# A change to a kernel

A Trainium2 kernel in Tile for eight cores. Each change is traced through the code before it is run; then its result is given, and at the end why.

## The inputs

From the reference program:

~~~python
D_MODEL = 1024
BATCH = 1
SEQ = 2048
DEPTH = 1
D_PLE = 256
GRID_W = 64
D_NA = D_MODEL // 2
NA_HEADS = 8
NA_HEAD_DIM = D_NA // NA_HEADS
NA_WIN_H = 8
NA_WIN_W = 16
NA_QBLOCK_W = 16
NA_KBLOCK_W = 32
NA_BIAS_H = 2 * NA_WIN_H - 1
NA_BIAS_W = 2 * NA_WIN_W - 1
D_ML = D_MODEL - D_NA
ML_HEADS = 4
ML_HEAD_DIM = D_ML // ML_HEADS
ML_CONV = 5
ML_CHUNK = 128
N_GATES = 4 * ML_HEADS
D_IN = 3 * D_NA + 4 * D_ML + N_GATES
D_MIX = D_NA + D_ML
N_GROUPS = 4
EXPERTS_PER_GROUP = 8
N_EXPERTS = N_GROUPS * EXPERTS_PER_GROUP
TOP_K = 2
D_EXPERT = 512
MOE_BLOCK = 128
EPS = 1e-6
NEG_INF = -1e30
kernel_name = 'hybrid_na2d_mlstm_hmoe_encoder'
_drawn_inputs = setup_float32
def setup_float32(seed: int = 0) -> dict:
    key = jax.random.key(0)
    ks = jax.random.split(key, 26)
    f32 = jnp.float32
    def nrm(k, shape, scale):
        return jax.random.normal(k, shape, f32) * scale
    def gain(k, shape):
        return 1.0 + nrm(k, shape, 0.02)
    f_bias = jnp.linspace(3.0, 6.0, ML_HEADS, dtype=f32)
    b_gate = jnp.concatenate([
        nrm(ks[2], (DEPTH, ML_HEADS), 0.1),
        f_bias + nrm(ks[3], (DEPTH, ML_HEADS), 0.1),
        nrm(ks[4], (DEPTH, ML_HEADS), 0.1),
        f_bias + nrm(ks[5], (DEPTH, ML_HEADS), 0.1)], axis=-1)
    return {
        'x': nrm(ks[0], (BATCH, SEQ, D_MODEL), 1.0),
        'p': nrm(ks[1], (DEPTH, BATCH, SEQ, D_PLE), 1.0),
        'w_in': nrm(ks[6], (DEPTH, D_MODEL, D_IN), D_MODEL ** -0.5),
        'b_gate': b_gate,
        'conv_w': nrm(ks[7], (DEPTH, ML_CONV, 2 * D_ML), ML_CONV ** -0.5),
        'conv_b': nrm(ks[8], (DEPTH, 2 * D_ML), 0.02),
        'rpb': nrm(ks[9], (DEPTH, NA_HEADS, NA_BIAS_H, NA_BIAS_W), 0.1),
        'g_na': gain(ks[10], (DEPTH, D_NA)),
        'g_ml': gain(ks[11], (DEPTH, D_ML)),
        'w_out': nrm(ks[12], (DEPTH, D_MIX, D_MODEL), D_MIX ** -0.5),
        'g_mix': gain(ks[13], (DEPTH, D_MODEL)),
        'g_moe': gain(ks[14], (DEPTH, D_MODEL)),
        'w_route_group': nrm(ks[15], (DEPTH, D_MODEL, N_GROUPS), D_MODEL ** -0.5),
        'b_route_group': nrm(ks[16], (DEPTH, N_GROUPS), 0.01),
        'w_route_expert': nrm(ks[17], (DEPTH, D_MODEL, N_EXPERTS), D_MODEL ** -0.5),
        'b_route_expert': nrm(ks[18], (DEPTH, N_EXPERTS), 0.01),
        'w_exp_gate': nrm(ks[19], (DEPTH, N_EXPERTS, D_MODEL, D_EXPERT), D_MODEL ** -0.5),
        'w_exp_up': nrm(ks[20], (DEPTH, N_EXPERTS, D_MODEL, D_EXPERT), D_MODEL ** -0.5),
        'w_exp_down': nrm(ks[21], (DEPTH, N_EXPERTS, D_EXPERT, D_MODEL), D_EXPERT ** -0.5),
        'g_ple': gain(ks[22], (DEPTH, D_MODEL)),
        'w_ple': nrm(ks[23], (DEPTH, D_PLE, D_MODEL), D_PLE ** -0.5),
        'w_ple_gate': nrm(ks[24], (DEPTH, D_MODEL, D_MODEL), D_MODEL ** -0.5),
        'g_final': gain(ks[25], (D_MODEL,)),
    }
def setup_float32(seed=0):
    import zlib
    import numpy as np
    out = dict(_drawn_inputs(seed))
    spreads = {}
    factors = {'conv_b': 5.146,
     'g_na': 8.677,
     'g_ml': 16.028,
     'b_route_group': 29.642,
     'b_route_expert': 15.853,
     'g_ple': 64.0,
     'g_final': 7.855,
     'g_moe': 4.965}
    for name, (base, spread) in spreads.items():
        noise = np.random.default_rng([zlib.crc32(name.encode()), seed]).standard_normal(out[name].shape)
        drawn = base * np.exp(spread * noise) if base else spread * noise
        out[name] = jnp.asarray(drawn.astype(out[name].dtype))
    for name, factor in factors.items():
        out[name] = (out[name] * factor).astype(out[name].dtype)
    return out
def setup_inputs():
    return {k: jnp.asarray(v).astype(jnp.bfloat16) for k, v in setup_float32(0).items()}
~~~

## The kernel

This version passes the check below. Parts that the changes do not touch are left out, as marked.

~~~python
import math
from contextlib import ExitStack
import numpy as np
import ml_dtypes
import concourse.bass as bass
from concourse import mybir
from concourse.masks import make_identity
from concourse.kernels.custom_comms.mesh import tile_mesh_allgather_device, tile_mesh_einops_device, MESH_ALLTOALL_FLAT_PATTERN
dt = mybir.dt
AF = mybir.ActivationFunctionType
OP = mybir.AluOpType
AX = mybir.AxisListType
BF, F16, F32, F32R, I32 = dt.bfloat16, dt.float16, dt.float32, dt.float32r, dt.int32
NPBF = ml_dtypes.bfloat16
GRP = [list(range(8))]
EPS = 1e-6
BIG = 1e30
# ... lines 18 to 21 left out
NTM = 20
def input_shard_spec():
    return {}
def _np_consts():
    c = {}
    q = np.arange(128)
    qr, qc = q // 16, q % 16
    m = np.zeros((128, 9, 16, 32), np.float32)
    for rt, R in enumerate((0, 8, 24)):
        for ct, j in enumerate((0, 1, 3)):
            kr0 = KR0[R // 8]
            for n in range(16):
                for l in range(32):
                    kr, kc = kr0 + n, KB[j] + l
                    r, cc = R + qr, 16 * j + qc
                    rs = np.clip(r - 4, 0, 24)
                    cs = np.clip(cc - 8, 0, 48)
# ... lines 39 to 43 left out
    mk = np.stack([np.where(s <= l, 0.0, BIG), np.where(s >= l, 0.0, BIG)], 1)
# ... lines 45 to 48 left out
def kernel(tc, ins, outs, dbg=None):
    nc = tc.nc
    out = outs[0]
    consts = _np_consts()
    pid = nc.partition_id()
    head = pid // 2
    V, S, G, T = nc.vector, nc.scalar, nc.gpsimd, nc.tensor
    def dram(name, shape, d):
        return nc.dram_tensor(name, shape, d).ap()
# ... lines 58 to 64 stand in the diff
    utab = dram("utab", [23, 64], BF)
    es = ExitStack()
    with es:
        cst = es.enter_context(tc.tile_pool(name="cst", bufs=1))
        ps = es.enter_context(tc.psum_pool(name="ps", bufs=1))
        keep = es.enter_context(tc.tile_pool(name="keep", bufs=1))
        def big(d=F32, n=512):
            return ps.tile([128, n], d, name="pbig", tag="big", bufs=4)
        def ptr(d=BF, n=1024):
            return ps.tile([128, n], d, name="ptr", tag="tr", bufs=2)
        def psm(p, n, d=F32):
            return ps.tile([p, n], d, name="psm", tag="sm", bufs=2)
        def a2a(dst, src):
            tile_mesh_einops_device(tc, dst, src, rearrange=MESH_ALLTOALL_FLAT_PATTERN, replica_groups=GRP)
        def share(dst, src, **how):
            with tc.collective(replica_groups=GRP, shared_outs=[dst], sems=1) as cl:
                (recv,) = cl.sems
                n = cl.remote_dma_broadcast_einops(dst, src, remote_sem=recv, **how)
                cl.wait_inc(recv, n, acquire=[dst])
        x_in, w_in = ins["x"][0], ins["w_in"][0]
        mix = es.enter_context(ExitStack())
        A = mix.enter_context(tc.tile_pool(name="A", bufs=1))
        NA = mix.enter_context(tc.tile_pool(name="NA", bufs=1))
        GT = mix.enter_context(tc.tile_pool(name="GT", bufs=1))
        ow = ExitStack()
        OW = ow.enter_context(tc.tile_pool(name="OW", bufs=1, side="right"))
# ... lines 91 to 123 stand in the diff
        V.tensor_copy(idb[:], idf[:])
        idh = cst.tile([128, 128], F16, name="idh")
        V.tensor_copy(idh[:], idf[:])
        onesf = cst.tile([128, 128], F32, name="onesf")
        V.memset(onesf[:], 1.0)
        mhalf = cst.tile([128, 16], F32, name="mhalf")
        V.memset(mhalf[:], -0.5)
        iof = cst.tile([128, 128], F32, name="iof")
# ... lines 132 to 141 stand in the diff
        V.tensor_copy(cols[:], prw[:])
# ... lines 143 to 149 stand in the diff
                V.tensor_scalar(wA[:, k, :], wst[:, k, :], gmix[:, k:k + 1], None, OP.mult)
            else:
                S.activation(wA[:, k, :], wst[:, k, :], AF.Copy, scale=gmix[:, k:k + 1])
        qT = A.tile([64, 2048], F32R, name="qT")
        kT = A.tile([64, 2048], F32R, name="kT")
        vT = A.tile([128, 2048], F16, name="vT")
        vB = Z.tile([64, 8, 4, 128], F16, name="vB")
# ... lines 157 to 172 stand in the diff
                    xs = OW.tile([128, 512], F32, name="xs", tag="xs", bufs=1)
                    V.scalar_tensor_tensor(xs[:], own[:, h, q * 512:(q + 1) * 512], ors[:, h:h + 1], gmb[:, q * 512:(q + 1) * 512], OP.mult, OP.mult)
                    pt = ptr(F32, 512)
                    for k in range(4):
                        T.transpose(pt[:, k * 128:(k + 1) * 128], xs[:, k * 128:(k + 1) * 128], idf[:])
                    V.tensor_copy(ownT[:, q * 4:q * 4 + 4, h * 128:(h + 1) * 128], pt[:].rearrange("p (k t) -> p k t", k=4))
            pg = psm(16, 256)
# ... lines 180 to 200 left out
        def conv(blk):
            lo = blk * 512
            for a in range(2):
                pcv = big()
                for k in range(5):
                    T.matmul(pcv[:], cdg[:, a, k, :], zq[:, a, lo + k:lo + k + 512], start=k == 0, stop=k == 4)
                th2 = Z.tile([128, 512], F32, name="th2", tag="th2", bufs=2)
                S.activation(th2[:], pcv[:], AF.Tanh, scale=0.5, bias=cbh[:, a:a + 1])
                G.tensor_scalar(th2[:], th2[:], 1.0, None, OP.add)
                V.scalar_tensor_tensor((qml, kml)[a][:, lo:lo + 512], pcv[:], cw[:, a, 5:6], th2[:], OP.add, OP.mult)
        ms = Z.tile([128, 16], F32, name="ms")
        rs = Z.tile([128, 16], F32, name="rs")
# ... lines 213 to 219 stand in the diff
            nc.sync.dma_start(utab[4:19, 16:47], ins["rpb"][0][bass.ds(pid, 1)].rearrange("o a b -> (o a) b"))
# ... lines 221 to 227 stand in the diff
            for hf in range(2):
                pu = big()
                T.matmul(pu[:, 0:384], Jb[:], Ur[:, hf * 384:(hf + 1) * 384], start=True, stop=True)
                V.tensor_copy(U[:, hf * 8:hf * 8 + 8, :], pu[:, 0:384].rearrange("p (n l) -> p n l", n=8))
# ... lines 232 to 238 left out
        def vtiles(blk):
            for g in (2 * blk, 2 * blk + 1):
                pt = psm(128, 256, F16)
# ... lines 242 to 245 left out
        def na_group(R8, j):
# ... lines 247 to 260 left out
            pt = ptr(F16, 512)
# ... lines 262 to 264 left out
            PT = NA.tile([128, 512], F16, name="PT", tag="PT", bufs=2)
            V.tensor_copy(PT[:, :n], pt[:, :n])
            po = psm(128, 64)
            for t in range(nk):
                T.matmul(po[:], PT[:, t * 128:(t + 1) * 128], Vt[:, kr0 // 4 + t, j, :], start=t == 0, stop=t == nk - 1)
            os_ = NA.tile([128, 64], F32, name="os_", tag="os_", bufs=3)
# ... lines 271 to 277 stand in the diff
            for jj in range(4):
                j = blk * 4 + jj
                xt = xts[j]
                stats(xt[:], ms[:, j:j + 1])
                pt = ptr(BF, 1024)
                for k in range(8):
                    T.transpose(pt[:, k * 128:(k + 1) * 128], xt[:, k * 128:(k + 1) * 128], idb[:])
                dst = aT[:, :, jj * 128:(jj + 1) * 128]
                src = pt[:].rearrange("p (k t) -> p k t", k=8)
                if jj % 2:
                    S.copy(dst, src)
                else:
                    V.tensor_copy(dst, src)
# ... lines 291 to 297 stand in the diff
                dg = Z.tile([128, 128], F32, name="dg", tag="dg", bufs=2)
                V.tensor_scalar(dg[:], idf[:], rs[:, j:j + 1], None, OP.mult)
                T.matmul(prb[:, jj * 128:(jj + 1) * 128], onesf[:], dg[:], start=True, stop=True)
            rb = rbs[blk] = Z.tile([128, 512], F32, name="rb", tag="rb", bufs=2)
            S.copy(rb[:], prb[:])
        def zmm(blk):
            aT, rb = aTs[blk], rbs[blk]
            t0 = blk * 512
            for m in range(4):
                pz = big()
# ... lines 308 to 322 left out
        mlm = GT.tile([128, 1024], BF, name="mlm")
# ... lines 324 to 326 left out
        def ml_gates():
# ... lines 328 to 331 left out
            gv = gat_all.rearrange("r g (h l) -> r g h l", h=2)
            for d in range(2):
                for a, t in enumerate((GI, GF)):
# ... lines 335 to 341 stand in the diff
            S.activation(e1[:], e1[:], AF.Ln, bias=1.0)
            lf = GT.tile([48, 128], F32, name="lf")
            V.scalar_tensor_tensor(lf[:], GF[:], 0.0, e1[:], OP.min, OP.subtract)
            bb = GT.tile([48, 128], F32, name="bb")
            cc = GT.tile([48, 128], F32, name="cc")
# ... lines 347 to 396 left out
            V.tensor_tensor(ww[:, 2, :], col[:, 1, :], col[:, 2, :], OP.add)
            V.tensor_scalar(ww[:, 2, :], ww[:, 2, :], -1.0, math.log(4.0 * math.sqrt(128.0)), OP.mult, OP.add)
            V.tensor_copy(ww[:, 3, :], bc[:, 2, :])
# ... lines 400 to 410 stand in the diff
        P1 = es.enter_context(tc.tile_pool(name="P1", bufs=1, side="right"))
        Wg = P1.tile([128, 4, 8, 512], BF, name="Wg")
# ... lines 413 to 419 stand in the diff
        for j in range(4):
# ... lines 421 to 429 stand in the diff
        conv(1)
        zmm(3)
        vtiles(3)
        conv(2)
        conv(3)
# ... lines 435 to 443 stand in the diff
            Cp = B.tile([128, 2, 17, 65], F16, name="Cp")
            us = ExitStack()
            U_ = us.enter_context(tc.tile_pool(name="U_", bufs=1))
            V.memset(Va[:, :, 64:65], 1.0)
            kt = U_.tile([128, 16, 128], F16, name="kt")
            for g in range(4):
                pt = psm(128, 256, F16)
# ... lines 451 to 454 left out
                pt = ptr(F16, 512)
# ... lines 456 to 479 left out
            B2 = mix.enter_context(tc.tile_pool(name="B2", bufs=1))
# ... lines 481 to 513 left out
                na_group(2, j)
            ml_group(0)
# ... lines 516 to 523 stand in the diff
            V.reciprocal(dn[:], dn[:])
            for d in range(2):
# ... lines 526 to 619 stand in the diff
            G.iota(jtab[:, h], pattern=[[0, 4], [256, 8]], base=h * 128, channel_multiplier=1, allow_small_or_imprecise_dtypes=True)
        G.iota(gtab[:], pattern=[[1, 4], [0, 8]], base=1, channel_multiplier=0, allow_small_or_imprecise_dtypes=True)
# ... lines 622 to 632 stand in the diff
            hT = D.tile([128, 8, 128], F32, name="hT", tag="hT", bufs=2)
            for q in range(2):
                pt = ptr(F32, 512)
                for k in range(4):
                    T.transpose(pt[:, k * 128:(k + 1) * 128], h1[:, h, (q * 4 + k) * 128:(q * 4 + k + 1) * 128], idf[:])
                S.copy(hT[:, q * 4:q * 4 + 4, :].rearrange("p k t -> p (k t)"), pt[:])
# ... lines 639 to 647 left out
        def sc(name, n=1):
            return C.tile([128, 2, n], F32, name=name)
# ... lines 650 to 685 left out
        for h in range(2):
            for a in range(2):
                V.scalar_tensor_tensor(jk[:, h], lem[:, h], t8[:, h, a:a + 1], jtab[:, h, :], OP.is_equal, OP.mult, accum_out=jf[:, h, a:a + 1])
# ... lines 689 to 796 stand in the diff
            pt = ptr(BF, 1024)
            for k in range(8):
                T.transpose(pt[:, k * 128:(k + 1) * 128], X[:, k * 128:(k + 1) * 128], idb[:])
            V.tensor_copy(XT[:].rearrange("p k t -> p (k t)"), pt[:])
# ... lines 801 to 819 left out
        def moe_down(hT_, er, n, si, i):
            pq = big()
# ... lines 822 to 826 left out
            else:
                V.tensor_copy(Y[:], pq[:])
            w = G.indirect_dma_start(out=e_buf[n], out_offset=bass.IndirectOffsetOnAxis(ap=si, axis=0), in_=Y[:], in_offset=None, bounds_check=2047, oob_is_err=False)
            for o in scat[n]:
                tc.declare_no_dep(w.ins, o.ins, reason="slots hold distinct tokens")
            scat[n].append(w)
# ... lines 833 to 838 stand in the diff
            if i + 1 < NT_STATIC:
                XTs.append(moe_xt(Xs[i + 1]))
            if i + 3 < NT_STATIC:
                Xs.append(moe_in(ix[:, 0, i + 3:i + 4]))
            hids.append(moe_gu(XTs[i], er_of(tei[0:1, i:i + 1])))
# ... lines 844 to 857 left out
        for n in range(2):
            for i in range(NT_STATIC):
                moe_down(hTs[i], er_of(tei[0:1, i:i + 1]), n, ix[:, 1, i:i + 1], i)
# ... lines 861 to 896 stand in the diff
            share(every[:], ob[:], repeat="R p f -> S p R f")
            nc.sync.dma_start(out[0].rearrange("(r h p) f -> p h r f", h=2, p=128)[:, h], every[:])
~~~

## The check

Each version is built for the chip and then run in the instruction-level simulator with its race detector on. The run must end, and the outputs must be finite and agree with the reference within bounds. A version can fail by a data race, a semaphore race, a deadlock, NaN or inf, wrong values, a read of memory that it has not written, or a refusal by the build. The simulator fills memory that was never written with NaN and refuses most reads of bytes that still belong to an earlier tile. Tile gives a tile its slot at its first write; tiles of one tag take their slots in the order in which the code first writes them, while other ready work may be reordered; a deadlock over slots is found when the kernel is built.

## Change 1, to the kernel above

~~~diff
--- before.py
+++ after.py
@@ -58,7 +58,6 @@
     gat_all = dram("gat_all", [8, 16, 256], F32)
     na_snd = dram("na_snd", [8, 256, 64], F32)
     na_rcv = dram("na_rcv", [8, 256, 64], F32)
-    ml_rcv = dram("ml_rcv", [8, 128, 128], F32)
     t_all = dram("t_all", [2, 1024, 1024], BF)
     e_buf = [dram("e_buf%d" % n, [2048, 512], BF) for n in range(2)]
     e_rcv = [dram("e_rcv%d" % n, [2048, 512], BF) for n in range(2)]
@@ -91,33 +90,33 @@
         zs = mix.enter_context(ExitStack())
         Z = zs.enter_context(tc.tile_pool(name="Z", bufs=1))
         xts = {}
+        x_ld = {}
+        def after(dma, first, sync=False):
+            cls = mybir.DependencyClass.Sync if sync else mybir.DependencyClass.NoSync
+            tc.add_manual_dep(dma.ins, first.ins.name, mybir.DependencyInfo(cls, mybir.DependencyReason.DATA), reason="issue order")
         def load_x(j):
             xts[j] = Z.tile([128, 1024], BF, name="xt", tag="xt", bufs=4)
-            nc.sync.dma_start(xts[j][:], x_in[j * 128:(j + 1) * 128, :])
+            x_ld[j] = nc.sync.dma_start(xts[j][:], x_in[j * 128:(j + 1) * 128, :])
         load_x(0)
         load_x(1)
         wr = w_in.rearrange("(k p) e -> p k e", p=128)
         rows = cst.tile([20, 128], BF, name="rows")
-        nc.scalar.dma_start(rows[0:8], ins["g_mix"][0].rearrange("(k p) -> k p", p=128))
+        nc.sync.dma_start(rows[0:8], ins["g_mix"][0].rearrange("(k p) -> k p", p=128))
         wst = OW.tile([128, 8, 512], BF, name="wst")
         for a, (c0, st, n) in enumerate(((0, 64, 64), (512, 64, 64), (1536, 0, 128), (2048, 0, 128), (1024, 64, 64), (2560, 64, 64))):
             o = (0, 64, 128, 256, 384, 448)[a]
             off = pid * 64 + c0 if st else head * 128 + c0
-            eng = nc.sync if a % 2 else nc.scalar
-            eng.dma_start(wst[:, :, o:o + n], wr[:, :, bass.ds(off, n)])
+            nc.sync.dma_start(wst[:, :, o:o + n], wr[:, :, bass.ds(off, n)])
         for j in range(2, 4):
             load_x(j)
         for a in range(2):
             cs = slice(8 + 6 * a, 13 + 6 * a)
-            nc.scalar.dma_start(rows[cs], ins["conv_w"][0][:, bass.ds(head * 128 + 512 * a, 128)])
-            nc.scalar.dma_start(rows[13 + 6 * a:14 + 6 * a], ins["conv_b"][0][bass.ds(head * 128 + 512 * a, 128)].rearrange("(o c) -> o c", o=1))
+            nc.sync.dma_start(rows[cs], ins["conv_w"][0][:, bass.ds(head * 128 + 512 * a, 128)])
+            nc.sync.dma_start(rows[13 + 6 * a:14 + 6 * a], ins["conv_b"][0][bass.ds(head * 128 + 512 * a, 128)].rearrange("(o c) -> o c", o=1))
         own = keep.tile([128, 2, 1024], BF, name="own")
-        nc.scalar.dma_start(own[:], x_in[bass.ds(pid * 256, 256), :].rearrange("(a p) d -> p a d", p=128))
+        nc.sync.dma_start(own[:], x_in[bass.ds(pid * 256, 256), :].rearrange("(a p) d -> p a d", p=128))
         sig_o = keep.tile([128, 2, 512], F32, name="sig_o")
-        bg16 = cst.tile([16, 1], BF, name="bg16")
-        nc.scalar.dma_start(bg16[:], ins["b_gate"][0].rearrange("(p o) -> p o", o=1))
         wO = OW.tile([128, 8, 528], F32R, name="wO")
-        nc.gpsimd.dma_start(wO[:], wr[:, :, 3072:3600])
         idf = cst.tile([128, 128], F32, name="idf")
         make_identity(nc, idf[:])
         idb = cst.tile([128, 128], BF, name="idb")
@@ -132,10 +131,8 @@
         G.iota(iof[:], pattern=[[1, 128]], base=0, channel_multiplier=0, allow_small_or_imprecise_dtypes=True)
         tokid = cst.tile([128, 16], F32, name="tokid")
         G.iota(tokid[:], pattern=[[128, 16]], base=1, channel_multiplier=1, allow_small_or_imprecise_dtypes=True)
-        def rsqrt_mean(dst, src, n, cols):
-            t = cst.tile([128, 16], F32, name="rsq_t", tag="rsq_t", bufs=4)
-            V.tensor_scalar(t[:, :cols], src, 1.0 / n, EPS, OP.mult, OP.add)
-            G.tensor_tensor(dst, t[:, :cols], mhalf[:, :cols], OP.pow)
+        def rsqrt_eps(dst, src):
+            G.tensor_scalar(dst, src, EPS, -0.5, OP.add, OP.pow)
         cols = cst.tile([128, 20], F32, name="cols")
         prw = psm(128, 20, BF)
         T.transpose(prw[:], rows[:], idb[0:20, 0:20])
@@ -143,7 +140,7 @@
         gmix = cols[:, 0:8]
         cw = cols[:, 8:20].rearrange("p (a k) -> p a k", a=2)
         gmb = OW.tile([128, 1024], BF, name="gmb")
-        nc.scalar.dma_start(gmb[:], ins["g_mix"][0].partition_broadcast(128))
+        nc.sync.dma_start(gmb[:], ins["g_mix"][0].partition_broadcast(128))
         wA = Z.tile([128, 8, 512], F32R, name="wA")
         for k in range(8):
             if k % 2:
@@ -157,16 +154,16 @@
         qml = A.tile([128, 2048], F16, name="qml")
         kml = A.tile([128, 2048], F16, name="kml")
         bg = cst.tile([16, 1], F32, name="bg")
-        V.tensor_copy(bg[:], bg16[:])
+        nc.gpsimd.dma_start(bg[:], ins["b_gate"][0].rearrange("(p o) -> p o", o=1))
         def stats(xt, ms):
             junk = Z.tile([128, 1024], BF, name="junk", tag="junk", bufs=1)
-            S.activation(junk[:], xt, AF.Square, accum_out=ms)
+            S.activation(junk[:], xt, AF.Square, scale=1.0 / 32.0, accum_out=ms)
         def own_phase():
             oms = OW.tile([128, 2], F32, name="oms")
             ors = OW.tile([128, 2], F32, name="ors")
             for h in range(2):
                 stats(own[:, h, :], oms[:, h:h + 1])
-            rsqrt_mean(ors[:], oms[:], 1024, 2)
+            rsqrt_eps(ors[:], oms[:])
             ownT = OW.tile([128, 8, 256], F32R, name="ownT")
             for h in range(2):
                 for q in range(2):
@@ -213,7 +210,7 @@
         bias = NA.tile([128, 9, 16, 32], BF, name="bias")
         Vt = NA.tile([128, 8, 4, 64], F16, name="Vt")
         def na_tables():
-            nc.scalar.dma_start(bias[:], nc.inline_tensor(consts["namask"], name="namask").ap().rearrange("p (a n l) -> p a n l", a=9, n=16))
+            nc.sync.dma_start(bias[:], nc.inline_tensor(consts["namask"], name="namask").ap().rearrange("p (a n l) -> p a n l", a=9, n=16))
             zt = Z.tile([23, 64], BF, name="zt")
             V.memset(zt[:], 0.0)
             nc.sync.dma_start(utab, zt[:])
@@ -221,7 +218,7 @@
             Ur = Z.tile([128, 768], BF, name="Ur")
             for qr in range(8):
                 src = bass.AP(utab.tensor, utab.offset + qr * 64, [[1, 16], [64, 16], [1, 48]])
-                (nc.sync if qr % 2 else nc.scalar).dma_start(Ur[qr * 16:(qr + 1) * 16].rearrange("p (n l) -> p n l", n=16), src)
+                nc.sync.dma_start(Ur[qr * 16:(qr + 1) * 16].rearrange("p (n l) -> p n l", n=16), src)
             Jb = Z.tile([128, 128], BF, name="Jb")
             nc.sync.dma_start(Jb[:], nc.inline_tensor(consts["flip"], name="flip").ap())
             U = Z.tile([128, 16, 48], BF, name="U")
@@ -271,7 +268,7 @@
             S.activation(os_[:], po[:], AF.Copy, scale=rc[:, 0:1])
             for hf in range(2):
                 dst = na_snd[R8 * 2 + hf].rearrange("(r c) f -> r c f", c=64)[:, j * 16:j * 16 + 16, :]
-                (nc.sync if hf and R8 < 2 else nc.scalar).dma_start(dst, os_[hf * 64:hf * 64 + 64, :])
+                nc.sync.dma_start(dst, os_[hf * 64:hf * 64 + 64, :])
         aTs, rbs = {}, {}
         def zprep(blk):
             aT = aTs[blk] = Z.tile([128, 8, 512], F32R, name="aT", tag="aT", bufs=2)
@@ -291,7 +288,7 @@
                 if j + 4 < 16:
                     load_x(j + 4)
             b4 = slice(blk * 4, blk * 4 + 4)
-            rsqrt_mean(rs[:, b4], ms[:, b4], 1024, 4)
+            rsqrt_eps(rs[:, b4], ms[:, b4])
             prb = big()
             for jj in range(4):
                 j = blk * 4 + jj
@@ -335,7 +332,7 @@
                     for hh in range(1):
                         src = gv[:, bass.ds(head + (2 * d + a) * 4, 1), :, :].rearrange("r o h l -> (r o) h l")
                         nc.sync.dma_start(t[32 * d:32 * d + 16, :], src)
-            nc.scalar.dma_start(mlm[:], nc.inline_tensor(consts["mlmask"], name="mlmask").ap())
+            nc.sync.dma_start(mlm[:], nc.inline_tensor(consts["mlmask"], name="mlmask").ap())
             e1 = GT.tile([48, 128], F32, name="e1")
             S.activation(e1[:], GF[:], AF.Abs)
             S.activation(e1[:], e1[:], AF.Exp, scale=-1.0)
@@ -400,11 +397,14 @@
             S.activation(ww[:].rearrange("p a b -> p (a b)"), ww[:].rearrange("p a b -> p (a b)"), AF.Exp)
         zz = cst.tile([128, 512], BF, name="zz")
         G.memset(zz[:], 0.0)
-        def load_w(t, n):
+        def load_w(t, n, pace=None):
             for g in range(4):
-                nc.sync.dma_start(t[:, g], ins[n][0][bass.ds(pid + 8 * g, 1)].rearrange("o (k p) f -> p (o k) f", p=128))
+                d = nc.sync.dma_start(t[:, g], ins[n][0][bass.ds(pid + 8 * g, 1)].rearrange("o (k p) f -> p (o k) f", p=128))
+                if pace:
+                    after(d, x_ld[pace[g]])
         zprep(0)
         zprep(1)
+        nc.gpsimd.dma_start(wO[:], wr[:, :, 3072:3600])
         zmm(0)
         own_phase()
         ow.close()
@@ -413,7 +413,6 @@
         na_tables()
         zprep(2)
         zmm(1)
-        load_w(Wg, "w_exp_gate")
         ml_gates()
         vtiles(0)
         vtiles(1)
@@ -421,9 +420,11 @@
             na_group(0, j)
         conv(0)
         zprep(3)
+        load_w(Wg, "w_exp_gate", (10, 12, 14, 15))
         zmm(2)
         for n in range(2):
-            nc.sync.dma_start(e_buf[n].rearrange("(a p) f -> p a f", p=128), zz[:].unsqueeze(1).to_broadcast([128, 16, 512]))
+            d = nc.sync.dma_start(e_buf[n].rearrange("(a p) f -> p a f", p=128), zz[:].unsqueeze(1).to_broadcast([128, 16, 512]))
+            after(d, x_ld[15])
         vtiles(2)
         for j in range(4):
             na_group(1, j)
@@ -435,9 +436,34 @@
         zs.close()
         P2 = es.enter_context(tc.tile_pool(name="P2", bufs=1, side="right"))
         Wu = P2.tile([128, 4, 8, 512], BF, name="Wu")
-        Wd = P2.tile([128, 4, 4, 1024], BF, name="Wd")
+        wo_ = ExitStack()
+        WO = wo_.enter_context(tc.tile_pool(name="WO", bufs=1, side="right"))
+        w_out = WO.tile([128, 8, 1024], F32R, name="w_out")
+        yn = WO.tile([128, 2, 8, 64], F32, name="yn")
+        ymb = WO.tile([128, 8, 128], F32, name="ymb")
+        g_moe = WO.tile([128, 1024], BF, name="g_moeb")
+        brt = WO.tile([128, 36], BF, name="brt")
+        wrs = WO.tile([128, 8, 36], BF, name="wrs")
+        rows2 = WO.tile([24, 128], BF, name="rows2")
+        for i, n in enumerate(("g_na", "g_ml")):
+            nc.sync.dma_start(rows2[4 * i:4 * i + 4], ins[n][0].rearrange("(k p) -> k p", p=128))
+        for i, n in enumerate(("g_moe", "g_ple")):
+            nc.sync.dma_start(rows2[8 + 8 * i:16 + 8 * i], ins[n][0].rearrange("(k p) -> k p", p=128))
+        nc.sync.dma_start(g_moe[:], ins["g_moe"][0].partition_broadcast(128))
+        nc.sync.dma_start(brt[:, 0:4], ins["b_route_group"][0].partition_broadcast(128))
+        nc.sync.dma_start(brt[:, 4:36], ins["b_route_expert"][0].partition_broadcast(128))
+        nc.sync.dma_start(wrs[:, :, 0:4], ins["w_route_group"][0].rearrange("(k p) e -> p k e", p=128))
+        nc.sync.dma_start(wrs[:, :, 4:36], ins["w_route_expert"][0].rearrange("(k p) e -> p k e", p=128))
         load_w(Wu, "w_exp_up")
-        load_w(Wd, "w_exp_down")
+        w_ov = ins["w_out"][0].rearrange("(k p) e -> p k e", p=128)
+        for k in range(0, 8, 2):
+            nc.gpsimd.dma_start(w_out[:, k:k + 2], w_ov[:, k:k + 2])
+        prw2 = psm(128, 24, BF)
+        T.transpose(prw2[:], rows2[:], idb[0:24, 0:24])
+        cols2 = keep.tile([128, 24], F32, name="cols2")
+        V.tensor_copy(cols2[:], prw2[:])
+        wrt = WO.tile([128, 8, 36], F32, name="wrt")
+        V.tensor_tensor(wrt[:], wrs[:], cols2[:, 8:16].unsqueeze(2).to_broadcast([128, 8, 36]), OP.mult)
         B = mix.enter_context(tc.tile_pool(name="B", bufs=1))
         if True:
             Va = B.tile([128, 16, 65], F16, name="Va")
@@ -516,8 +542,18 @@
             for j in range(4):
                 na_group(3, j)
             a2a(na_rcv.rearrange("a b c -> (a b c)"), na_snd.rearrange("a b c -> (a b c)"))
+            for h in range(2):
+                nc.sync.dma_start(yn[:, h], na_rcv[:, h * 128:(h + 1) * 128, :].rearrange("r p f -> p r f"))
             for g in range(1, 4):
                 ml_group(g)
+            for h in range(2):
+                sq = B2.tile([128, 8, 64], F32, name="sqn", tag="sqn", bufs=1)
+                S.activation(sq[:], yn[:, h], AF.Square, scale=0.125)
+                ss = B2.tile([128, 8], F32, name="ssn", tag="ssn", bufs=2)
+                V.tensor_reduce(ss[:], sq[:], axis=AX.X, op=OP.add)
+                r8 = B2.tile([128, 8], F32, name="r8n", tag="r8n", bufs=2)
+                rsqrt_eps(r8[:], ss[:])
+                V.tensor_tensor(yn[:, h], yn[:, h], r8[:].unsqueeze(2).to_broadcast([128, 8, 64]), OP.mult)
             dn = B2.tile([128, 2, 16], F32, name="dn")
             S.activation(dn[:], num[:, :, :, 64], AF.Abs)
             V.tensor_tensor(dn[:], dn[:], ww[:, 2, :].rearrange("p (a b) -> p a b", a=3)[:, 0:3:2, :], OP.max)
@@ -526,94 +562,67 @@
                 (V, G)[d].tensor_tensor(num[:, d, :, 0:64], num[:, d, :, 0:64], dn[:, d].unsqueeze(2).to_broadcast([128, 16, 64]), OP.mult)
             hm = B2.tile([128, 8, 128], F32, name="hm")
             V.tensor_tensor(hm[:].rearrange("p r (h f) -> p (r h) f", h=2), num[:, 0, :, 0:64], num[:, 1, :, 0:64], OP.add)
-            share(ml_rcv, hm[:], rearrange="R p S f -> S R p f")
+            share(ymb[:], hm[:], rearrange="R p S f -> S p R f")
         mix.close()
         C = es.enter_context(tc.tile_pool(name="C", bufs=1))
         dst_ = es.enter_context(ExitStack())
         D = dst_.enter_context(tc.tile_pool(name="D", bufs=1))
         def bcast(pool, name, ap, n):
             t = pool.tile([128, n], BF, name=name)
-            nc.scalar.dma_start(t[:], ap.partition_broadcast(128))
+            nc.sync.dma_start(t[:], ap.partition_broadcast(128))
             return t
-        yn = []
-        w_ob = D.tile([128, 8, 1024], BF, name="w_ob")
-        w_ov = ins["w_out"][0].rearrange("(k p) e -> p k e", p=128)
-        nc.sync.dma_start(w_ob[:, 0:4], w_ov[:, 0:4])
-        for h in range(2):
-            t = D.tile([128, 8, 64], F32, name="yn", tag="yn", bufs=2)
-            nc.scalar.dma_start(t[:], na_rcv[:, h * 128:(h + 1) * 128, :].rearrange("r p f -> p r f"))
-            yn.append(t)
-        nc.sync.dma_start(w_ob[:, 4:8], w_ov[:, 4:8])
-        g_na = bcast(D, "g_nab", ins["g_na"][0], 512)
-        g_ml = bcast(D, "g_mlb", ins["g_ml"][0], 512)
-        g_moe = bcast(D, "g_moeb", ins["g_moe"][0], 1024)
-        brt = D.tile([128, 36], BF, name="brt")
-        nc.scalar.dma_start(brt[:, 0:4], ins["b_route_group"][0].partition_broadcast(128))
-        nc.scalar.dma_start(brt[:, 4:36], ins["b_route_expert"][0].partition_broadcast(128))
-        wrs = D.tile([128, 8, 36], BF, name="wrs")
-        nc.scalar.dma_start(wrs[:, :, 0:4], ins["w_route_group"][0].rearrange("(k p) e -> p k e", p=128))
-        nc.scalar.dma_start(wrs[:, :, 4:36], ins["w_route_expert"][0].rearrange("(k p) e -> p k e", p=128))
-        gm8 = D.tile([128, 8], BF, name="gm8")
-        nc.scalar.dma_start(gm8[:], ins["g_moe"][0].rearrange("(k p) -> p k", p=128))
         trib = C.tile([128, 128], BF, name="trib")
-        nc.scalar.dma_start(trib[:], nc.inline_tensor(consts["tri"], name="tri").ap())
-        w_out = D.tile([128, 8, 1024], F32R, name="w_out")
-        for k in range(8):
-            if k % 2:
-                S.copy(w_out[:, k], w_ob[:, k])
-            else:
-                G.tensor_copy(w_out[:, k], w_ob[:, k])
+        nc.sync.dma_start(trib[:], nc.inline_tensor(consts["tri"], name="tri").ap())
+        pin = D.tile([128, 2, 256], BF, name="pin")
+        w_pl = D.tile([128, 2, 1024], BF, name="w_pl")
+        nc.sync.dma_start(pin[:], ins["p"][0][0][bass.ds(pid * 256, 256), :].rearrange("(a p) d -> p a d", p=128))
+        nc.sync.dma_start(w_pl[:], ins["w_ple"][0].rearrange("(k p) e -> p k e", p=128))
         h1 = C.tile([128, 2, 1024], F32, name="h1")
         w12 = C.tile([128, 2, 2], F32, name="w12")
         gix = C.tile([128, 2, 2], I32, name="gix")
-        def token_ms(src, tag):
-            m = C.tile([128, 1], F32, name="ms_" + tag, tag="ms_" + tag, bufs=2)
+        def mean_sq(dst, src):
             junk = C.tile([128, 1024], BF, name="junkc", tag="junkc", bufs=1)
-            S.activation(junk[:], src, AF.Square, accum_out=m[:])
-            r = C.tile([128, 1], F32, name="rs_" + tag, tag="rs_" + tag, bufs=2)
-            rsqrt_mean(r[:], m[:], 1024, 1)
-            return r
-        ym, pz, yT = [], [], []
-        for h in range(2):
-            t = D.tile([128, 8, 64], F32, name="ym", tag="ym", bufs=2)
-            nc.scalar.dma_start(t[:], ml_rcv[:, :, h * 64:(h + 1) * 64].rearrange("r p f -> p r f"))
-            ym.append(t)
-        def norm_na(h):
-            sq = D.tile([128, 8, 64], F32, name="sq", tag="sq", bufs=2)
-            S.activation(sq[:], yn[h][:], AF.Square)
-            ss = D.tile([128, 8], F32, name="ss", tag="ss", bufs=2)
-            V.tensor_reduce(ss[:], sq[:], axis=AX.X, op=OP.add)
-            r8 = D.tile([128, 8], F32, name="r8", tag="r8", bufs=2)
-            rsqrt_mean(r8[:], ss[:], 64, 8)
-            V.tensor_tensor(yn[h][:], yn[h][:], r8[:].unsqueeze(2).to_broadcast([128, 8, 64]), OP.mult)
-            G.tensor_tensor(yn[h][:].rearrange("p a b -> p (a b)"), yn[h][:].rearrange("p a b -> p (a b)"), g_na[:], OP.mult)
-        def norm_ml(h):
-            sq = D.tile([128, 4, 128], F32, name="sq", tag="sq", bufs=2)
-            y4 = ym[h][:].rearrange("p (m a) b -> p m (a b)", a=2)
-            S.activation(sq[:], y4, AF.Square)
-            ss = D.tile([128, 8], F32, name="ss", tag="ss", bufs=2)
-            V.tensor_reduce(ss[:, 0:4], sq[:], axis=AX.X, op=OP.add)
-            r8 = D.tile([128, 8], F32, name="r8", tag="r8", bufs=2)
-            rsqrt_mean(r8[:, 0:4], ss[:, 0:4], 128, 4)
-            for m in range(4):
-                V.scalar_tensor_tensor(y4[:, m], y4[:, m], r8[:, m:m + 1], sig_o[:, h, m * 128:(m + 1) * 128], OP.mult, OP.mult)
-        def project(h, src, k0):
+            S.activation(junk[:, 0:src.shape[-1]], src, AF.Square, scale=1.0 / 32.0, accum_out=dst)
+        def small(name, n=1):
+            return C.tile([128, n], F32, name=name, tag=name, bufs=2)
+        pz = []
+        def project(h, y, k0):
             pt = ptr(F32, 512)
-            y = src[:].rearrange("p a b -> p (a b)")
             for k in range(4):
                 T.transpose(pt[:, k * 128:(k + 1) * 128], y[:, k * 128:(k + 1) * 128], idf[:])
             yT = D.tile([128, 4, 128], F32R, name="yT", tag="yT", bufs=2)
-            V.tensor_copy(yT[:].rearrange("p k t -> p (k t)"), pt[:])
+            V.tensor_tensor(yT[:], pt[:].rearrange("p (k t) -> p k t", k=4), cols2[:, k0:k0 + 4].unsqueeze(2).to_broadcast([128, 4, 128]), OP.mult)
             for n in range(2):
                 for k in range(4):
                     T.matmul(pz[h][n][:], yT[:, k, :], w_out[:, k0 + k, n * 512:(n + 1) * 512], start=k0 + k == 0, stop=k0 + k == 7)
+        def norm_ml(h):
+            ym = ymb[:, :, h * 64:(h + 1) * 64]
+            sq = D.tile([128, 8, 64], F32, name="sq", tag="sq", bufs=2)
+            S.activation(sq[:], ym, AF.Square, scale=1.0 / math.sqrt(128.0))
+            ss = small("ss4", 4)
+            V.tensor_reduce(ss[:], sq[:].rearrange("p (m a) b -> p m (a b)", a=2), axis=AX.X, op=OP.add)
+            r4 = small("r4", 4)
+            rsqrt_eps(r4[:], ss[:])
+            y = D.tile([128, 512], F32, name="y", tag="y", bufs=2)
+            for m in range(4):
+                V.scalar_tensor_tensor(y[:, m * 128:(m + 1) * 128].rearrange("p (a b) -> p a b", a=2), ym[:, 2 * m:2 * m + 2], r4[:, m:m + 1],
+                                       sig_o[:, h, m * 128:(m + 1) * 128].rearrange("p (a b) -> p a b", a=2), OP.mult, OP.mult)
+            return y[:]
+        pp = C.tile([128, 2, 1024], BF, name="pp")
+        for h in range(2):
+            pt = ptr(BF, 1024)
+            for k in range(2):
+                T.transpose(pt[:, k * 128:(k + 1) * 128], pin[:, h, k * 128:(k + 1) * 128], idb[:])
+            pT = D.tile([128, 2, 128], BF, name="pT", tag="pT", bufs=2)
+            S.copy(pT[:].rearrange("p k t -> p (k t)"), pt[:, 0:256])
+            for n in range(2):
+                pq = big()
+                for k in range(2):
+                    T.matmul(pq[:], pT[:, k, :], w_pl[:, k, n * 512:(n + 1) * 512], start=k == 0, stop=k == 1)
+                S.copy(pp[:, h, n * 512:(n + 1) * 512], pq[:])
         for h in range(2):
             pz.append([big(), big()])
-            norm_na(h)
-            project(h, yn[h], 0)
-        V.tensor_tensor(sig_o[:], sig_o[:], g_ml[:].unsqueeze(1).to_broadcast([128, 2, 512]), OP.mult)
-        wrt = D.tile([128, 8, 36], F32, name="wrt")
-        V.tensor_tensor(wrt[:], wrs[:], gm8[:].unsqueeze(2).to_broadcast([128, 8, 36]), OP.mult)
+            project(h, yn[:, h].rearrange("p a b -> p (a b)"), 0)
         jtab = C.tile([128, 2, 32], F32, name="jtab")
         gtab = C.tile([128, 32], F32, name="gtab")
         for h in range(2):
@@ -622,11 +631,12 @@
         tbs_ = []
         lg = C.tile([128, 2, 36], F32, name="lg")
         for h in range(2):
-            norm_ml(h)
-            project(h, ym[h], 4)
+            project(h, norm_ml(h), 4)
             for n in range(2):
                 V.tensor_tensor(h1[:, h, n * 512:(n + 1) * 512], pz[h][n][:], own[:, h, n * 512:(n + 1) * 512], OP.add)
-            r1 = token_ms(h1[:, h, :], "h1")
+            m1, r1 = small("m1"), small("r1")
+            mean_sq(m1[:], h1[:, h, :])
+            rsqrt_eps(r1[:], m1[:])
             tb_ = D.tile([128, 1024], BF, name="tb_", tag="tb_", bufs=2)
             V.scalar_tensor_tensor(tb_[:], h1[:, h, :], r1[:, 0:1], g_moe[:], OP.mult, OP.mult)
             tbs_.append(tb_)
@@ -689,108 +699,94 @@
         V.tensor_copy(gix[:], jf[:])
         dst_.close()
         C2 = es.enter_context(tc.tile_pool(name="C2", bufs=1))
-        pp = C2.tile([128, 2, 1024], BF, name="pp")
         w_pg = C2.tile([128, 8, 1024], BF, name="w_pg")
+        g_fin = C2.tile([128, 1024], BF, name="g_finb")
         Mx = es.enter_context(ExitStack())
         M = Mx.enter_context(tc.tile_pool(name="M", bufs=1))
-        pin = M.tile([128, 2, 256], BF, name="pin")
-        w_pl = M.tile([128, 2, 1024], BF, name="w_pl")
-        nc.scalar.dma_start(pin[:], ins["p"][0][0][bass.ds(pid * 256, 256), :].rearrange("(a p) d -> p a d", p=128))
-        nc.scalar.dma_start(w_pl[:], ins["w_ple"][0].rearrange("(k p) e -> p k e", p=128))
-        g_ple = bcast(C2, "g_pleb", ins["g_ple"][0], 1024)
-        g_fin = bcast(C2, "g_finb", ins["g_final"][:], 1024)
-        nc.scalar.dma_start(w_pg[:], ins["w_ple_gate"][0].rearrange("(k p) e -> p k e", p=128))
-        oneb = C2.tile([128, 128], BF, name="oneb")
+        wo_.close()
+        P3 = es.enter_context(tc.tile_pool(name="P3", bufs=1, side="right"))
+        Wd = P3.tile([128, 4, 4, 1024], BF, name="Wd")
+        oneb = C.tile([128, 128], BF, name="oneb")
         G.memset(oneb[:], 1.0)
-        iob = C2.tile([128, 128], BF, name="iob")
+        iob = C.tile([128, 128], BF, name="iob")
         G.tensor_copy(iob[:], iof[:])
-        for h in range(2):
-            pt = ptr(BF, 1024)
-            for k in range(2):
-                T.transpose(pt[:, k * 128:(k + 1) * 128], pin[:, h, k * 128:(k + 1) * 128], idb[:])
-            pT = M.tile([128, 2, 128], BF, name="pT", tag="pT", bufs=2)
-            S.copy(pT[:].rearrange("p k t -> p (k t)"), pt[:, 0:256])
-            for n in range(2):
-                pq = big()
-                for k in range(2):
-                    T.matmul(pq[:], pT[:, k, :], w_pl[:, k, n * 512:(n + 1) * 512], start=k == 0, stop=k == 1)
-                S.copy(pp[:, h, n * 512:(n + 1) * 512], pq[:])
-        code = M.tile([128, 16], F32, name="code")
+        code = C.tile([128, 16], F32, name="code")
         V.tensor_copy(code[:].unsqueeze(2), cda[:].rearrange("p r (h c) -> p (r h) c", c=8)[:, :, bass.ds(pid, 1)])
-        mk = M.tile([128, 4, 16], BF, name="mk")
+        mk = C.tile([128, 4, 16], BF, name="mk")
         for g in range(4):
             V.tensor_scalar(mk[:, g, :], code[:], float(g + 1), None, OP.is_equal)
         pf = psm(128, 128)
         mkf = mk[:].rearrange("p g t -> p (g t)")
         T.matmul(pf[:, 0:64], trib[:], mkf, start=True, stop=True)
         T.matmul(pf[:, 64:128], oneb[:], mkf, start=True, stop=True)
-        pft = M.tile([128, 2, 4, 16], F32, name="pft")
+        pft = C.tile([128, 2, 4, 16], F32, name="pft")
         V.tensor_copy(pft[:].rearrange("p a g t -> p (a g t)"), pf[:])
         tot_ = pft[:, 1].rearrange("p g t -> p (g t)")
-        inc = M.tile([128, 4, 16], F32, name="inc")
+        inc = C.tile([128, 4, 16], F32, name="inc")
         V.tensor_tensor_scan(inc[:].rearrange("p g t -> p (g t)"), onesf[:, 0:64], tot_, 0.0, OP.mult, OP.add)
-        ng = M.tile([128, 4], F32, name="ng")
+        ng = C.tile([128, 4], F32, name="ng")
         V.tensor_reduce(ng[:], pft[:, 1], axis=AX.X, op=OP.add)
-        i16 = M.tile([128, 16], F32, name="i16")
+        i16 = C.tile([128, 16], F32, name="i16")
         V.tensor_scalar(i16[:], iof[:, 0:16], 128.0, None, OP.mult)
-        cmp_ = M.tile([128, 4, 16], F32, name="cmp_")
+        cmp_ = C.tile([128, 4, 16], F32, name="cmp_")
         V.tensor_tensor(cmp_[:], ng[:].unsqueeze(2).to_broadcast([128, 4, 16]), i16[:].unsqueeze(1).to_broadcast([128, 4, 16]), OP.is_gt)
-        tg = M.tile([128, 4], F32, name="tg")
+        tg = C.tile([128, 4], F32, name="tg")
         V.tensor_reduce(tg[:], cmp_[:], axis=AX.X, op=OP.add)
-        ti = M.tile([128, 4], F32, name="ti")
+        ti = C.tile([128, 4], F32, name="ti")
         V.tensor_tensor_scan(ti[:], onesf[:, 0:4], tg[:], 0.0, OP.mult, OP.add)
-        tbs = M.tile([128, 4], F32, name="tbs")
+        tbs = C.tile([128, 4], F32, name="tbs")
         V.tensor_tensor(tbs[:], ti[:], tg[:], OP.subtract)
-        pb_ = M.tile([128, 4], F32, name="pb_")
+        pb_ = C.tile([128, 4], F32, name="pb_")
         V.tensor_tensor(pb_[:], inc[:, :, 15], ng[:], OP.subtract)
         V.scalar_tensor_tensor(pb_[:], tbs[:], 128.0, pb_[:], OP.mult, OP.subtract)
-        val = M.tile([128, 4, 16], F32, name="val")
+        val = C.tile([128, 4, 16], F32, name="val")
         V.tensor_tensor(val[:], inc[:], pft[:, 1], OP.subtract)
         V.tensor_tensor(val[:], val[:], pft[:, 0], OP.add)
         V.tensor_tensor(val[:], val[:], pb_[:].unsqueeze(2).to_broadcast([128, 4, 16]), OP.add)
         V.scalar_tensor_tensor(val[:], val[:], 1.0, mk[:], OP.add, OP.mult)
-        slot = M.tile([128, 16], F32, name="slot")
+        slot = C.tile([128, 16], F32, name="slot")
         V.tensor_reduce(slot[:], val[:].rearrange("p g t -> p t g"), axis=AX.X, op=OP.add)
-        sli = M.tile([128, 16], I32, name="sli")
+        sli = C.tile([128, 16], I32, name="sli")
         V.tensor_scalar(sli[:], slot[:], -1.0, None, OP.add)
-        lhi = M.tile([128, 2, 16], I32, name="lhi")
+        lhi = C.tile([128, 2, 16], I32, name="lhi")
         V.tensor_scalar(lhi[:, 0, :], sli[:], 127, None, OP.bitwise_and)
         V.tensor_scalar(lhi[:, 1, :], sli[:], 7, None, OP.arith_shift_right)
-        lhf = M.tile([128, 2, 16], F32, name="lhf")
+        lhf = C.tile([128, 2, 16], F32, name="lhf")
         V.tensor_copy(lhf[:], lhi[:])
-        hoh = M.tile([128, 16, NTM], F16, name="hoh")
+        hoh = C.tile([128, 16, NTM], F16, name="hoh")
         V.tensor_tensor(hoh[:], iof[:, 0:NTM].unsqueeze(1).to_broadcast([128, 16, NTM]), lhf[:, 1].unsqueeze(2).to_broadcast([128, 16, NTM]), OP.is_equal)
         V.tensor_tensor(hoh[:], hoh[:], tokid[:].unsqueeze(2).to_broadcast([128, 16, NTM]), OP.mult)
         pix = psm(128, NTM)
         for t in range(16):
-            lo = M.tile([128, 128], BF, name="lo", tag="lo", bufs=4)
-            V.tensor_scalar(lo[:], iob[:], lhf[:, 0, t:t + 1], None, OP.is_equal)
+            lo = C.tile([128, 128], BF, name="lo", tag="lo", bufs=4)
+            (G if t % 3 == 2 else V).tensor_scalar(lo[:], iob[:], lhf[:, 0, t:t + 1], None, OP.is_equal)
             T.matmul(pix[:], lo[:], hoh[:, t, :], start=t == 0, stop=t == 15)
-        ixf = M.tile([128, 2, NTM], F32, name="ixf")
+        ixf = C.tile([128, 2, NTM], F32, name="ixf")
         V.tensor_scalar(ixf[:, 0, :], pix[:], -1.0, 0.0, OP.add, OP.max)
         V.tensor_scalar(ixf[:, 1, :], pix[:], 0.0, 5000.0, OP.is_equal, OP.mult)
         V.tensor_tensor(ixf[:, 1, :], ixf[:, 1, :], ixf[:, 0, :], OP.add)
-        ixi = M.tile([128, 3, NTM], I32, name="ixi")
+        ixi = C.tile([128, 3, NTM], I32, name="ixi")
         V.tensor_copy(ixi[:, 0, :], ixf[:, 0, :])
         V.tensor_scalar(ixi[:, 1, :], ixi[:, 0, :], 127, None, OP.bitwise_and)
         V.tensor_scalar(ixi[:, 2, :], ixi[:, 0, :], 128, None, OP.bitwise_and)
-        lob = M.tile([128, 2, NTM], F32, name="lob")
+        lob = C.tile([128, 2, NTM], F32, name="lob")
         V.tensor_copy(lob[:], ixi[:, 1:3, :])
         V.scalar_tensor_tensor(ixf[:, 0, :], lob[:, 1, :], 15.0, ixf[:, 0, :], OP.mult, OP.add)
         V.tensor_tensor(ixf[:, 0, :], lob[:, 0, :], ixf[:, 0, :], OP.add)
         V.tensor_scalar(ixf[:, 0, :], ixf[:, 0, :], 0.5, None, OP.mult)
-        ix = M.tile([128, 2, NTM], I32, name="ix")
+        ix = C.tile([128, 2, NTM], I32, name="ix")
         V.tensor_copy(ix[:], ixf[:])
-        tef = M.tile([1, NTM + 1], F32, name="tef")
+        tef = C.tile([1, NTM + 1], F32, name="tef")
         V.tensor_scalar(tef[:, 0:NTM], iof[0:1, 0:NTM], tbs[0:1, 1:2], None, OP.is_ge)
         for g in (2, 3):
             V.scalar_tensor_tensor(tef[:, 0:NTM], iof[0:1, 0:NTM], tbs[0:1, g:g + 1], tef[:, 0:NTM], OP.is_ge, OP.add)
         V.tensor_copy(tef[:, NTM:NTM + 1], ti[0:1, 3:4])
-        tei = M.tile([1, NTM + 1], I32, name="tei")
+        tei = C.tile([1, NTM + 1], I32, name="tei")
         V.tensor_copy(tei[:], tef[:])
+        gath = []
         def moe_in(gi):
             X = M.tile([128, 1024], BF, name="X", tag="X", bufs=3)
-            G.indirect_dma_start(out=X[:], out_offset=None, in_=t_all.rearrange("a b c -> (a b) c"), in_offset=bass.IndirectOffsetOnAxis(ap=gi, axis=0))
+            gath.append(G.indirect_dma_start(out=X[:], out_offset=None, in_=t_all.rearrange("a b c -> (a b) c"), in_offset=bass.IndirectOffsetOnAxis(ap=gi, axis=0)))
             return X
         def moe_xt(X):
             XT = M.tile([128, 8, 128], BF, name="XT", tag="XT", bufs=3)
@@ -833,6 +829,10 @@
         def er_of(ap):
             return T.value_load(ap, min_val=0, max_val=3)
         Xs = [moe_in(ix[:, 0, i:i + 1]) for i in range(3)]
+        for g in range(4):
+            after(nc.sync.dma_start(Wd[:, g], ins["w_exp_down"][0][bass.ds(pid + 8 * g, 1)].rearrange("o (k p) f -> p (o k) f", p=128)), gath[2], True)
+        after(nc.sync.dma_start(w_pg[:], ins["w_ple_gate"][0].rearrange("(k p) e -> p k e", p=128)), gath[2], True)
+        after(nc.sync.dma_start(g_fin[:], ins["g_final"][:].partition_broadcast(128)), gath[2], True)
         XTs = [moe_xt(Xs[0])]
         hids, hTs = [], []
         for i in range(NT_STATIC):
@@ -861,36 +861,40 @@
             a2a(e_rcv[n].rearrange("a b -> (a b)"), e_buf[n].rearrange("a b -> (a b)"))
         Mx.close()
         E = es.enter_context(tc.tile_pool(name="E", bufs=1))
-        for n in range(2):
+        pq = [[big(), big()] for h in range(2)]
+        m2, m3 = [C.tile([128, 2, 2], F32, name=n) for n in ("m2", "m3")]
+        rT = E.tile([128, 2, 8, 128], BF, name="rT")
+        for q in range(2):
             for h in range(2):
+                hn = h1[:, h, q * 512:(q + 1) * 512]
                 for a in range(2):
                     Yg = E.tile([128, 512], BF, name="Yg", tag="Yg", bufs=4)
-                    G.indirect_dma_start(out=Yg[:], out_offset=None, in_=e_rcv[n], in_offset=bass.IndirectOffsetOnAxis(ap=gix[:, h, a:a + 1], axis=0))
-                    hn = h1[:, h, n * 512:(n + 1) * 512]
+                    G.indirect_dma_start(out=Yg[:], out_offset=None, in_=e_rcv[q], in_offset=bass.IndirectOffsetOnAxis(ap=gix[:, h, a:a + 1], axis=0))
                     V.scalar_tensor_tensor(hn, Yg[:], w12[:, h, a:a + 1], hn, OP.mult, OP.add)
-        rTs = []
+                mean_sq(m2[:, h, q:q + 1], hn)
+                pt = ptr(F32, 512)
+                for k in range(4):
+                    T.transpose(pt[:, k * 128:(k + 1) * 128], hn[:, k * 128:(k + 1) * 128], idf[:])
+                V.tensor_tensor(rT[:, h, q * 4:q * 4 + 4], pt[:].rearrange("p (k t) -> p k t", k=4), cols2[:, 16 + q * 4:20 + q * 4].unsqueeze(2).to_broadcast([128, 4, 128]), OP.mult)
+                for n in range(2):
+                    for k in range(q * 4, q * 4 + 4):
+                        T.matmul(pq[h][n][:], rT[:, h, k, :], w_pg[:, k, n * 512:(n + 1) * 512], start=k == 0, stop=k == 7)
         for h in range(2):
             h2 = h1[:, h, :]
-            r2 = token_ms(h2, "h2")
-            rb_ = E.tile([128, 1024], BF, name="rb_", tag="rb_", bufs=2)
-            V.scalar_tensor_tensor(rb_[:], h2, r2[:, 0:1], g_ple[:], OP.mult, OP.mult)
-            rT = E.tile([128, 8, 128], BF, name="rT", tag="rT", bufs=2)
-            pt = ptr(BF, 1024)
-            for k in range(8):
-                T.transpose(pt[:, k * 128:(k + 1) * 128], rb_[:, k * 128:(k + 1) * 128], idb[:])
-            S.copy(rT[:].rearrange("p k t -> p (k t)"), pt[:])
-            rTs.append(rT)
-        for h in range(2):
-            h2 = h1[:, h, :]
+            r2 = small("r2")
+            V.tensor_tensor(r2[:], m2[:, h, 0:1], m2[:, h, 1:2], OP.add)
+            rsqrt_eps(r2[:], r2[:])
+            V.tensor_scalar(r2[:], r2[:], 0.5, None, OP.mult)
             for n in range(2):
-                pq = big()
-                for k in range(8):
-                    T.matmul(pq[:], rTs[h][:, k, :], w_pg[:, k, n * 512:(n + 1) * 512], start=k == 0, stop=k == 7)
+                hn = h1[:, h, n * 512:(n + 1) * 512]
                 sgm = E.tile([128, 512], F32, name="sgm", tag="sgm", bufs=2)
-                S.activation(sgm[:], pq[:], AF.Tanh, scale=0.5)
+                S.activation(sgm[:], pq[h][n][:], AF.Tanh, scale=r2[:, 0:1])
                 V.scalar_tensor_tensor(sgm[:], sgm[:], 1.0, pp[:, h, n * 512:(n + 1) * 512], OP.add, OP.mult)
-                V.scalar_tensor_tensor(h2[:, n * 512:(n + 1) * 512], sgm[:], 0.5, h2[:, n * 512:(n + 1) * 512], OP.mult, OP.add)
-            r3 = token_ms(h2, "h3")
+                V.scalar_tensor_tensor(hn, sgm[:], 0.5, hn, OP.mult, OP.add)
+                mean_sq(m3[:, h, n:n + 1], hn)
+            r3 = small("r3")
+            V.tensor_tensor(r3[:], m3[:, h, 0:1], m3[:, h, 1:2], OP.add)
+            rsqrt_eps(r3[:], r3[:])
             ob = E.tile([128, 1024], BF, name="ob", tag="ob", bufs=2)
             V.scalar_tensor_tensor(ob[:], h2, r3[:, 0:1], g_fin[:], OP.mult, OP.mult)
             every = E.tile([128, 8, 1024], BF, name="every%d" % h)
~~~

### Trace

1. Diff inventory.
- `ml_rcv` is dropped. `after` and `x_ld` are new.
- Most loads move to `nc.sync`; `bg` becomes a casting `gpsimd` load, and the `wO` load moves behind `zprep(1)`.
- `rsqrt_mean` becomes `rsqrt_eps`, with the mean folded into the Square scale.
- `load_w(Wg…)` moves behind `zprep(3)`, and the zero fills get order edges.
- A new right-side pool `WO` holds `w_out`, `yn`, `ymb`, `g_moe`, `brt`, `wrs`, `rows2` and `wrt`; `cols2` goes to `keep`.
- The neighbourhood norm runs inside `B2`, and the mLSTM share writes `ymb` directly.
- `project` and `norm_ml` are rewritten, and `pp` is computed earlier.
- Routing tiles move from `M` to `C`; `Wd` moves to `P3`.
- The tail splits the gate projection over `q`.

2. Norm scales. `scale=1.0 / 32.0` before Square gives the sum of x²/1024. `scale=0.125` gives /64, and `1.0 / math.sqrt(128.0)` gives /128. `rsqrt_eps` then computes (src+EPS)^-0.5. Its operands `rs`, `oms`, `ss`, `m1`, `m2` and `m3` are all SBUF fp32, so the GpSimd engine may read them. The old form already ran `pow` on that engine. The arithmetic is equivalent.

3. Do the manual edges point at existing loads, in a direction without a cycle? `load_x(j + 4)` in `zprep(0)` makes 4..7, `zprep(1)` 8..11 and `zprep(2)` 12..15. `load_w(Wg, …, (10, 12, 14, 15))` is traced after `zprep(3)`, so every key exists. `after(d, x_ld[..])` passes the later instruction as the source and the earlier one's name as the target, so the later load depends on the earlier one. Both are on sync, and a NoSync order suffices since their bytes are disjoint.

4. `wO` is loaded after `zprep(1)` and before `own_phase()`, its consumer. `ow.close()` still follows. `bg` is [16,1] and bf16 to fp32; the Trainium skill's DMA page ties a cast to the GpSimd queue, which is the one used. The same holds for `w_out`: k = 0, 2, 4, 6, each [128,2,1024], covers all eight slices.

5. `rows2`: `g_na` goes to rows 0:4, `g_ml` to 4:8, `g_moe` to 8:16 and `g_ple` to 16:24. All 24 rows are written before `T.transpose(prw2[:], rows2[:], idb[0:24, 0:24])`. The output has 24 bf16 columns, an even count, so the paired PSUM words are intact. `cols2[p,k]` is the gain of feature 128k+p within its vector. `wrt` uses columns 8:16 against `wrs[p,k,e]`, as `gm8` did.

6. Does the new share land the right numbers? `hm` is [p, S, f], with f = h*64+feature. Receiver S gets `ymb[p, R, f]`. The old route gave `ml_rcv[R, p, h*64:(h+1)*64]` and read it as p R f. The slice `ymb[:, :, h * 64:(h + 1) * 64]` is the same data. For m=0 the pair is R=0,1; for m=3 it is R=6,7, matching `sig_o[:, h, 384:512]`.

7. Can a peer write `ymb` while its bytes still belong to a Z tile? `ymb` is named in `shared_outs=[dst]`, and the language's collective has ready signals that its peers wait for. `cl.wait_inc(recv, n, acquire=[dst])` orders the arrival before `norm_ml`. The printed output share also lands directly in an SBUF tile, `every`, with the rank in a middle free dimension. The `p` dimension leads in `ymb` too, so no later dimension steps partitions.

8. `yn`: `a2a` writes `na_rcv` before the two loads, and each load fills [128,8,64]. Square, reduce and multiply follow with `sqn`, bufs=1, h=0 then h=1; the second write waits for the first reduce. Nothing the first `a2a` needs stands behind those loads in printed order: every `na_snd` store is traced earlier.

9. `project`: for k0=0, columns 0:4 are `g_na`; for k0=4, columns 4:8 are `g_ml`. `V.tensor_tensor` has one PSUM input and one SBUF input, which the PSUM page allows. `sig_o` no longer receives `g_ml`, and the gain is applied once. `start` falls at k=0 and `stop` at k=7. The `pp` loop uses four `big` tiles, each copied out before the four `pz` tiles claim slots in the same order.

10. Space. `WO` holds 32768 + 4096 + 4096 + 2048 + 72 + 576 + 256 + 1152 = 45064 bytes. It replaces a 32768-byte `Wd` in that phase, so growth is about 12 KiB. Right side: 32768 + 32768 + 45064 = 110600. Printed left pools: A 28672, NA above 16 KiB, keep about 8.3 KiB, Cp 4420, Va 2080, `hm` 4096. The full total cannot be formed, as B and B2 lines are left out; the printed sizes leave a wide margin. Later phases shrink, because `w_ob` and `w_out` leave D.

11. Pool order. `wo_` opens above P2 on the right and closes before `P3`. Left pools C, C2 and M are on the other side; Z already closed while P1 was open. The last WO readers are the projections, `tb_` with `g_moe`, and the router on `wrt` and `brt`. `Wd` is written later into that space behind tracked releases.

12. Does the Sync edge to `gath[2]` close a cycle? X has three slots, so gathers 0, 1 and 2 need no release by expert work. They need `ix` and `t_all`. `ix` needs `trib`, loaded on sync earlier. `Wd` is needed only by `moe_down`. The chain runs one way. `w_pg` and `g_fin` are first read in the tail.

13. Routing: `C` stays open to the end. `lo` has four slots over 16 trips; t=2, 5, 8, 11, 14 run on GpSimd with SBUF operands only. `iob`, `oneb` and `lhf` are written first.

14. Tail. `pq` holds exactly four `big` slots. First writes are (0,0), (0,1), (1,0), (1,1) at q=0, matching allocation. Does a q=0 group's bit state survive until q=1? Each group owns its bank, and transposes go to the `tr` banks, so no `first_mm` clears another group's bits. At q=0, k=0..3 run; at q=1, k=4..7. `rT` columns 16:20 and then 20:24 are `g_ple`. `pq` is linear in h2, so applying r2*0.5 as the tanh scale equals the old normalised input with `scale=0.5`. Transposes read `hn` before the final update, which is ordered by the accesses. `m2` and `m3` have both halves written before their sums.

15. Weighing. No fault was found in the printed lines. The riskiest new access is the remote write into `ymb`, closed by `shared_outs=[dst]` and the acquire in `wait_inc`. Residual risk lies in the unseen pool sizes and in the builder's acceptance of the two-operation `pow`. The forecast is a pass.

Verdict before the run: it passes the check (chance of passing: 83 in 100).

### Result

The version was refused by the build.

~~~text
AssertionError: tensor_scalar on nc.gpsimd: op0=add and op1=pow must each be one of bypass, add, subtract, mult, max, min, is_equal, is_gt, is_ge, is_le, is_lt, the Pool engine's TENSOR_SCALAR op set (neuron-cc: NCC_IXCG966 "Instruction engine check failed (Pool)"; a bit-vector op pair is a Vector-engine-only form there, NCC_IBIR766). not_equal and the bit-vector ops run on nc.vector.tensor_scalar; divide, pow, mod and abs_max on neither engine's tensor_scalar
~~~

## Trying a fix

The message refuses a `tensor_scalar` on `nc.gpsimd` whose op0 is `add` and op1 is `pow`. The only printed call of that shape is in the new helper: `G.tensor_scalar(dst, src, EPS, -0.5, OP.add, OP.pow)` in `rsqrt_eps`. `add` is in the Pool engine's listed set, while `pow` is not. The old `rsqrt_mean` used another instruction for the power, `G.tensor_tensor` against `mhalf`, so step 2's appeal to it does not carry over. Moving the call to `V` would not help: the message says that `pow` runs on neither engine's `tensor_scalar`. A repair must keep (src + EPS)^-0.5 and the folded means at every caller. The helper is the place, since all callers go through it: the add alone by `tensor_scalar`, then the power by `tensor_tensor` with the still-printed `mhalf`.

~~~diff
--- before.py
+++ after.py
@@ -133,5 +133,8 @@
         G.iota(tokid[:], pattern=[[128, 16]], base=1, channel_multiplier=1, allow_small_or_imprecise_dtypes=True)
         def rsqrt_eps(dst, src):
-            G.tensor_scalar(dst, src, EPS, -0.5, OP.add, OP.pow)
+            n = src.shape[-1]
+            t = cst.tile([128, 16], F32, name="rsq_t", tag="rsq_t", bufs=4)
+            V.tensor_scalar(t[:, :n], src, EPS, None, OP.add)
+            G.tensor_tensor(dst, t[:, :n], mhalf[:, :n], OP.pow)
         cols = cst.tile([128, 20], F32, name="cols")
         prw = psm(128, 20, BF)
~~~

The power returns to the form that the passing kernel built, and the add is a single allowed op. Printed callers pass 1, 2, 4 or 8 columns, within the 16 of `rsq_t` and `mhalf`. The scratch takes 256 bytes a partition, as before, and each slot frees after its own power. The new `is_equal` on `G` is in the listed set. The build stopped early, so a fault in pool space, the shared `ymb` or the manual edges may still be hidden. Chance of passing: 77 in 100.

The patched version passed the check.

The pass confirms that the refused form was the fault and that the build hid no second one; the patched version was not run on a chip. The patch cures the fault: the program now takes the power by an accepted instruction. It gives up the one-instruction helper, with an add on VectorE before each power. The add could likely stay on `G`, since the message lists `add`.

## Why change 1 failed

The rule that decides comes from the build's message: GpSimd's tensor_scalar takes each of its two operations from a fixed list. The message tests only the two operations, and `rsqrt_eps` fixes both, so any call of it meets the same assertion. Before the change the lines were protected because `V.tensor_scalar` did only a multiply and an add, and the power was a separate tensor_tensor with the -0.5 tile.

On a chip. The build refuses this version, so no program exists and nothing reaches a chip.

The trace in hindsight. Step 2 went wrong. It says "The old form already ran `pow` on that engine" and closes on arithmetic and on SBUF placement. It assumed that an operation legal in one instruction is legal in another on the same engine. The printed diff shows the swap, and shows the passing code spending a constant tile and a second instruction on the power, a hint that the scalar form might not be available. Step 15 does name "the builder's acceptance of the two-operation `pow`" as a residual risk, yet ranks the write into `ymb` above it and forecasts a pass.

Step 10 lists `Cp` and others for a left total it cannot form, then claims "a wide margin". The patched version shows that the pools fit, not by how much. Two of its left-side sizes are loose: the printed `keep` tiles `own`, `sig_o` and `cols2` take 8288 bytes, about 8.1 KiB and not 8.3, and the printed `NA` tiles take 16128 bytes, so "above 16 KiB" rests on lines that are left out.

Step 2 also lists `m2` and `m3` as operands of `rsqrt_eps`. The calls in the tail pass `r2` and `r3`, which hold the sums of their halves; this has no bearing on the refusal.

To carry over. When a change puts an ALU operation such as `pow` into another instruction, for instance from tensor_tensor into tensor_scalar, check that this instruction takes the operation on its engine, since use of the operation in the other instruction on that engine does not show it.
